# A change to a kernel

A Trainium2 kernel in raw Bass. Each change is traced through the code before it is run; then its result is given, and at the end why.

## The inputs

From the reference program:

~~~python
D_MODEL = 1024
BATCH = 1
SEQ = 128
DEPTH = 2
DEC_BATCH = 1
DEC_SEQ = 512
PAST_LEN = 128
GRID_W = 64
RET_HEADS = 4
RET_DK = 128
RET_DV = 256
RET_QK_W = RET_HEADS * RET_DK
RET_V_W = RET_HEADS * RET_DV
RET_CHUNK = 128
NA_HEADS = 8
NA_DH = 64
NA_W = NA_HEADS * NA_DH
NA_WIN_H = 8
NA_WIN_W = 16
Q_BLOCK = 128
D_FF = -(-8 * D_MODEL // (3 * 256)) * 256
ROPE_BASE = 10000.0
EPS = 1e-6
IN_WIDTHS = (RET_QK_W, RET_QK_W, RET_V_W, RET_V_W, NA_W, NA_W, NA_W)
IN_WIDTH = sum(IN_WIDTHS)
kernel_name = 'hybrid_retention_natten_diffusion_step'
_drawn_inputs = setup_inputs
def setup_inputs(seed: int = 0) -> dict:
    key = jax.random.key(seed)
    ks = jax.random.split(key, 24)
    f32 = jnp.float32
    nrm = lambda k, shape, s: jax.random.normal(k, shape, f32) * s
    gamma0 = 1.0 - 2.0 ** (-5.0 - np.arange(RET_HEADS, dtype=np.float32))
    logit0 = jnp.asarray(np.log(gamma0 / (1.0 - gamma0)), f32)
    return {
        'x_prompt': nrm(ks[0], (BATCH, SEQ, D_MODEL), 1.0),
        'x_sample': nrm(ks[1], (DEC_BATCH, DEC_SEQ, D_MODEL), 1.0),
        'cache_na_k': nrm(ks[2], (DEC_BATCH, DEPTH, PAST_LEN, NA_HEADS, NA_DH), 1.0),
        'cache_na_v': nrm(ks[3], (DEC_BATCH, DEPTH, PAST_LEN, NA_HEADS, NA_DH), 1.0),
        'state_ret': nrm(ks[4], (DEC_BATCH, DEPTH, 2, RET_HEADS, RET_DK, RET_DV), 0.5),
        'c': nrm(ks[5], (DEC_BATCH, D_MODEL), 1.0),
        'c_ctx': nrm(ks[6], (D_MODEL,), 1.0),
        'w_ada': nrm(ks[7], (DEPTH, D_MODEL, 6 * D_MODEL), 0.5 * D_MODEL ** -0.5),
        'b_ada': nrm(ks[8], (DEPTH, 6 * D_MODEL), 0.01),
        'norm_pre_mix': 1.0 + nrm(ks[9], (DEPTH, D_MODEL), 0.05),
        'norm_post_mix': 1.0 + nrm(ks[10], (DEPTH, D_MODEL), 0.05),
        'norm_pre_ffn': 1.0 + nrm(ks[11], (DEPTH, D_MODEL), 0.05),
        'norm_post_ffn': 1.0 + nrm(ks[12], (DEPTH, D_MODEL), 0.05),
        'w_in': nrm(ks[13], (DEPTH, D_MODEL, IN_WIDTH), D_MODEL ** -0.5),
        'ret_decay_logit': logit0[None, None, :] + nrm(ks[14], (DEPTH, 2, RET_HEADS), 0.1),
        'ret_gn_gain': 1.0 + nrm(ks[15], (DEPTH, RET_V_W), 0.05),
        'na_rpb': nrm(ks[16], (DEPTH, NA_HEADS, 2 * NA_WIN_H - 1, 2 * NA_WIN_W - 1), 0.02),
        'w_ret_out': nrm(ks[17], (DEPTH, RET_V_W, D_MODEL), RET_V_W ** -0.5),
        'w_na_out': nrm(ks[18], (DEPTH, NA_W, D_MODEL), NA_W ** -0.5),
        'w_gate': nrm(ks[19], (DEPTH, D_MODEL, 2 * D_MODEL), D_MODEL ** -0.5),
        'w_o': nrm(ks[20], (DEPTH, D_MODEL, D_MODEL), D_MODEL ** -0.5),
        'w_ffn_gate': nrm(ks[21], (DEPTH, D_MODEL, D_FF), D_MODEL ** -0.5),
        'w_ffn_up': nrm(ks[22], (DEPTH, D_MODEL, D_FF), D_MODEL ** -0.5),
        'w_ffn_down': nrm(ks[23], (DEPTH, D_FF, D_MODEL), D_FF ** -0.5),
    }
def setup_inputs(seed=0):
    import zlib
    import numpy as np
    out = dict(_drawn_inputs(seed))
    spreads = {}
    factors = {'norm_post_ffn': 2.787, 'na_rpb': 45.981}
    for name, (base, spread) in spreads.items():
        noise = np.random.default_rng([zlib.crc32(name.encode()), seed]).standard_normal(out[name].shape)
        drawn = base * np.exp(spread * noise) if base else spread * noise
        out[name] = __import__('jax').numpy.asarray(drawn.astype(out[name].dtype))
    for name, factor in factors.items():
        out[name] = (out[name] * factor).astype(out[name].dtype)
    return out
~~~

## The kernel

This version passes the check below. Parts that the changes do not touch are left out, as marked.

~~~python
from contextlib import ExitStack
import numpy as np
import concourse.bass as bass
from concourse import mybir
P = 128
D = 1024
KD = D // P
NS, NP_ = 512, 128
T = NS + NP_
HALF = T // 2
DEPTH = 2
RH, DV = 4, 256
NPAIR = 4
GW, GR = 64, 8
WIN = 16
DFF = 2816
FB = DFF // 256
ADA = 6 * KD
SLAB = 1024
RING, MORE = 4, 4
AHEAD = 3
TILES = T // P
CUT = 3 * P
# ... lines 24 to 32 stand in the diff
BIG = 1e30
# ... lines 34 to 49 left out
DIAG, CTX_DIAG = 384, 896
ORDER = (4, 0, 1, 2, 3)
RELW = 2 * NS
class Tally:
    def __init__(self, step=1):
        self.step, self.count = step, 0
    def add(self, n=1):
# ... lines 57 to 59 left out
class Units(Tally):
# ... lines 61 to 71 left out
    def get(self):
        self.eng.wait_ge(self.ready, self.count + 1)
        return self.tile()
    def release(self, instruction):
        instruction.then_inc(self.free[self.count % 2], 1)
        self.add()
    def wait_released(self, back):
        self.eng.wait_ge(self.free[(self.count - back) % 2], (self.count - back) // 2 + 1)
def build(nc, x_in, w_main, w_first, w_ada, params, decay, state_in, ctx_k, ctx_v, biases, ccol, cvec,
# ... lines 81 to 83 left out
    with ctx:
# ... lines 85 to 105 left out
        rope = fixed("rope", [P, 2, NS])
        rel = fixed("rel", [P, RELW], F16)
        pos = fixed("pos", [P, 2, NS], F16)
# ... lines 109 to 129 left out
        Z = top[0]
# ... lines 131 to 141 left out
        mix = at("mix", [P, TILES, D], Z)
# ... lines 143 to 247 left out
        w_in, w_hi, w_lo = ([sem(f"{n}{i}") for i in range(RING + MORE)] for n in ("w_in", "w_hi", "w_lo"))
# ... lines 249 to 254 left out
        unit_hi, const_in, cv_load, const_set, ada_done, cs_ready, mod_ready = sems("unit_hi const_in cv_load const_set ada_done cs_ready mod_ready")
        ss_ready, rt_ready, rr_ready, xn_ready, xs_ready = sems("ss_ready rt_ready rr_ready xn_ready xs_ready")
        tr_ready, tr_free, hmh_ready, hm_ready, z_ready, zh_ready, hm0_ready = sems("tr_ready tr_free hmh_ready hm_ready z_ready zh_ready hm0_ready")
        wo_done, gm_ready, rows_out, gains_in = sems("wo_done gm_ready rows_out gains_in")
        yv_ready, ysd_ready, yn_scaled, x_saved, x_back = sems("yv_ready ysd_ready yn_scaled x_saved x_back")
# ... lines 260 to 273 left out
        seven_done, seven_copied, seven_added, seven_gate, seven_up = sems("seven_done seven_copied seven_added seven_gate seven_up")
        ws_full, ws_hi, ws_ready, ts_full, ts_hi, ts_ready = sems("ws_full ws_hi ws_ready ts_full ts_hi ts_ready")
# ... lines 276 to 280 left out
        def flat(ap):
            return ap.rearrange("p a b -> p (a b)")
# ... lines 283 to 290 left out
        EARLY, CONSTS = 16 * 4, 16 * 3
# ... lines 292 to 305 left out
        slot, turn_of, prior = [], [], []
# ... lines 307 to 313 stand in the diff
            last[s_] = i
# ... lines 315 to 324 left out
        FIRST_ADA = DEPTH * ADA - 2 * KD - LAST_ADA
        ada_slot, ada_turn, ada_prior = [], [], []
        last, uses = [-1] * ADA_RING, [0] * ADA_RING
        for i in range(DEPTH * ADA - 2 * KD):
            beside = (i if i < FIRST_ADA else i - FIRST_ADA) < HEADS_ADA
            s_ = min(range(2, ADA_RING) if beside else range(ADA_RING), key=lambda n: last[n])
            uses[s_] += 1
            ada_slot.append(s_); ada_turn.append(uses[s_]); ada_prior.append(last[s_])
            last[s_] = i
        @block.tensor
        def _(pe):
# ... lines 336 to 446 left out
            for l in range(DEPTH):
# ... lines 448 to 665 left out
                def down_tile(u, b, t, weights, first, last):
                    for n in range(2):
                        hi, lo = weights[n]
                        for k in range(2):
                            mm = product(u[:, n, :], [m[:, b % 2, k, t * P:(t + 1) * P] for m in (hidh, hidl)],
                                         (hi[:, k, :], lo[:, k, :]), first and k == 0, last and k == 1)
# ... lines 672 to 679 left out
                    downs.add()
# ... lines 681 to 686 stand in the diff
                    t1_, t2_, t3_, t4_ = tsum
                    def quarters(n, w, of):
                        for k in range(4):
                            mm = product(place(r, n), [m[:, k * P:k * P + P] for m in w], [m[:, k, :] for m in of], k == 0, k == 3)
                        mm.then_inc(seven_done, 1)
                    pe.wait_ge(w_lo[slot[i]], turn_of[i])
                    if r:
# ... lines 694 to 700 stand in the diff
                    if r:
                        pe.wait_ge(seven_added, 7 * r - 1)
                    quarters(2, s1, t1_)
                    if r:
# ... lines 705 to 711 stand in the diff
                    quarters(5, a12, b21)
                    pe.wait_ge(seven_added, 7 * r + 2)
# ... lines 714 to 720 stand in the diff
                        for n in range(2):
                            seven((b - SEVEN) * 2 + n)
# ... lines 723 to 725 left out
                for b in range(1, FB - 1):
                    gate_up(b)
                    down(b - 1)
                gate_up(FB - 1)
# ... lines 730 to 732 left out
                for t in range(2):
                    units.append(U.take())
                    U.add()
                    down_tile(units[t], FB - 2, t, weights, True, False)
                pe.wait_ge(hid_ready, downs.value(2) * 2)
                last_weights = [slab(512)[1:] for _ in range(2)]
                for t in range(2):
                    down_tile(units[t], FB - 1, t, last_weights, False, True).then_inc(unit_ready, 1)
                for t in range(2, TILES):
                    u = U.take()
                    down_tile(u, FB - 2, t, weights, True, False)
# ... lines 744 to 749 left out
        def _(sp):
            def weights(i):
                if prior[i] >= 0:
                    sp.wait_ge(*slab_done[prior[i]])
                if i % PER_LAYER == WIDE:
                    l = i // PER_LAYER
# ... lines 756 to 759 left out
                sp.dma_start(raw[slot[i]][:, :], w_main[i]).then_inc(w_in[slot[i]], 16)
# ... lines 761 to 769 left out
        def _(g):
            g.memset(epsc[:, :], EPS).then_inc(const_set, 1)
            g.dma_start(x[:, :, :], x_in).then_inc(x_back, 16)
# ... lines 773 to 780 stand in the diff
                    i = adas.count
                    if ada_prior[i] >= 0:
                        g.wait_ge(ada_done, ada_prior[i] + 1)
                    g.dma_start(ada[ada_slot[i]][:, :], w_ada[i]).then_inc(ada_more[ada_slot[i]], 16)
                    adas.add()
            for l in range(DEPTH):
                if l:
                    g.wait_ge(hm_ready, 4 * l * TILES)
                    g.dma_start(x_keep, x[:, :, :]).then_inc(x_saved, 16)
# ... lines 790 to 792 left out
                for h in range(l * RH, (l + 1) * RH):
# ... lines 794 to 804 stand in the diff
# ... lines 805 to 816 left out
                if l == 0:
                    g.wait_ge(pt_done, 6 * NPAIR)
                    g.wait_ge(av_free, 4 * NPAIR)
                    modulation(8)
# ... lines 821 to 827 left out
# ... lines 828 to 853 stand in the diff
            g.wait_ge(st_saved, 16 * DEPTH * RH)
# ... lines 855 to 859 left out
        def _(act):
            U = Units(act, unit, unit_ready, unit_free)
            slabs, heads, lins, squares, tiles, hids = (Tally() for _ in range(6))
            def split(n=1):
                for _ in range(n):
                    i = slabs.count
                    if i < SLABS:
                        act.wait_ge(w_in[slot[i]], turn_of[i] * 16)
                        act.activation(wh[slot[i]][:, :], raw[slot[i]][:, :], ACT.Copy).then_inc(w_hi[slot[i]], 1)
                        slabs.add()
# ... lines 870 to 900 left out
            act.wait_ge(x_back, 16)
# ... lines 902 to 917 left out
            for c in range(KD):
# ... lines 919 to 926 stand in the diff
                        act.wait_ge(p_full, heads.count * 5)
                    act.activation(dst[:, :], dst[:, :], ACT.Exp)
                    at_f, at_b = (l * 2 * RH + d * RH + h for d in range(2))
                    for d, a_ in enumerate((at_f, at_b)):
                        act.activation(xf[:, d, :], pos[:, d, :], ACT.Exp, scale=lg[:, a_:a_ + 1])
# ... lines 932 to 936 left out
                    for n, (to, sw, scale) in enumerate(((qs, qsw, 1.0), (ks, ksw, K_SCALE))):
                        u = U.get()
                        for of, part in whole(u, to[:, :], l and h == 0):
                            a = act.activation(part, of, ACT.Copy, scale=scale)
                        U.release(a)
# ... lines 942 to 974 left out
                    def gate_c(c):
                        u = U.get()
                        U.release(act.activation(halves(sg[:, c, :]), u[:, :, 0:HALF], ACT.Silu))
# ... lines 978 to 988 left out
# ... lines 989 to 999 stand in the diff
                        act.activation(yrh[:, c, :], yret[:, c, :], ACT.Copy).then_inc(yr_hi, 1)
                head_root()
                for j in range(2):
                    for c in range(4):
                        u = U.get()
                        U.release(act.activation(halves(gate[:, c, :]), u[:, :, 0:HALF], ACT.Copy))
# ... lines 1006 to 1128 left out
                for t in range(TILES + 1):
                    if t == TILES - 1:
                        split(3)
                    if t < TILES:
                        u = U.get()
# ... lines 1134 to 1137 left out
                    if t < TILES:
                        act.wait_ge(xn_ready, 2 * l * TILES + t + 1)
                        root(x[:, t, :], t1[t % 2][:, :], ss2, rt2, t)
# ... lines 1141 to 1147 stand in the diff
                        u = U.get()
                        act.wait_ge(hid_ready, hids.count)
                        for of, part in whole(u, sig[:, :], b == 0 and n == 0):
                            a = act.activation(part, of, ACT.Silu)
                        U.release(a)
                        if more == 4:
                            split()
                        U.add()
                        U.wait_released(1)
                        act.activation(hidh[:, b % 2, n, :], sig[:, :], ACT.Copy).then_inc(hid_hi, 1)
                        hids.add()
                        if more == 4:
                            split()
                        else:
                            if n == 0:
                                token_sums((0, 1))
                            split()
                            if n == 0:
                                token_sums((3,))
                def pair_high(r, part):
                    i = slabs.count
                    if part == 0:
# ... lines 1170 to 1181 stand in the diff
                    act.activation(c1[r % 2][:, :], place(r, 0), ACT.Copy).then_inc(seven_copied, 1)
                def seven_block(b):
                    r = (b - SEVEN) * 2
                    pair_high(r + 1, 0)
                    seven_copy(r)
                    for part in (1, 2):
# ... lines 1188 to 1194 stand in the diff
                    if b == FB - 1:
                        split(2)
                    else:
# ... lines 1198 to 1215 stand in the diff
                            U.release(act.activation(mix[:, t, :], flat(u[:, :, :]), ACT.Copy))
# ... lines 1217 to 1219 left out
                            if t == 2:
# ... lines 1221 to 1228 stand in the diff
                        U.add()
# ... lines 1230 to 1232 left out
                        root(mix[:, t, :], xs[(tiles.count + min(t, 1)) % 2][:, :], ss1, rt1, t)
                    if l == 0 and t >= 1:
                        modulated(t - 1, am1[:, 1], mod[:, 1, SH1:SH1 + KD])
# ... lines 1236 to 1242 stand in the diff
            U = Units(dve, unit, unit_ready, unit_free)
            slabs, heads, lins, roots, hids, tiles, tiles_z, his, adas, layer, lows, merges = (Tally() for _ in range(12))
            def split(n=1):
                for _ in range(n):
                    i = slabs.count
                    if i < SLABS:
                        dve.wait_ge(w_hi[slot[i]], turn_of[i])
                        dve.tensor_tensor(wl[slot[i]][:, :], raw[slot[i]][:, :], f32(wh[slot[i]][:, :]), ALU.subtract)\
                           .then_inc(w_lo[slot[i]], 1)
                        slabs.add()
# ... lines 1253 to 1271 left out
            def add_residual(of, t):
                dve.drain()
                dve.tensor_tensor(x[:, t, :], x[:, t, :], of, ALU.add).then_inc(xn_ready, 1)
# ... lines 1275 to 1324 left out
            def modulation(n):
                for _ in range(n):
                    i = adas.count
                    l, chunk = divmod(i + 2 * KD, ADA)
                    chunk = ADA_ORDER[chunk]
                    dve.wait_ge(ada_more[ada_slot[i]], ada_turn[i] * 16)
                    for which in range(2):
                        dve.drain()
                        a = dve.tensor_tensor_reduce(junk[:, :], ada[ada_slot[i]][:, :], csb[:, which, :], 1.0,
                                                     par[:, l, B_ADA + chunk:B_ADA + chunk + 1], ALU.mult, ALU.add,
                                                     mod[:, l, chunk, which:which + 1])
                    a.then_inc(ada_done, 1)
                    adas.add()
# ... lines 1338 to 1365 left out
                a.then_inc(yn_scaled, 1)
# ... lines 1367 to 1373 stand in the diff
                                                 in1=sg[:, c, 0:NS], op0=ALU.mult, op1=ALU.mult)
                U.release(a)
# ... lines 1376 to 1396 left out
            for c in range(KD + 1):
# ... lines 1398 to 1402 left out
                if c >= 1:
# ... lines 1404 to 1420 stand in the diff
                        dve.tensor_tensor(dst[:, at_:at_ + P], dst[:, at_:at_ + P], ident[:, :], ALU.add)
                    if h:
                        head_scaled()
                    for n, (a, b) in enumerate(((qs, qsw), (ks, ksw))):
# ... lines 1425 to 1430 left out
                        dve.tensor_tensor(a[:, 0:NS], a[:, 0:NS], rope[:, 0, :], ALU.mult)
                        dve.tensor_tensor(b[:, :], b[:, :], rope[:, 1, :], ALU.mult)
# ... lines 1433 to 1440 stand in the diff
                        lo(to[:, :], of[:, :], hi[:, :]).then_inc(qk_ready, 1)
# ... lines 1442 to 1447 left out
                    u = U.get()
                    U.release(lo(vl[:, 0:4, :].rearrange("p (a b) n -> p a (b n)", a=2), u[:, :, :],
                                 vh[:, 0:4, :].rearrange("p (a b) n -> p a (b n)", a=2)))
                    wait_hi()
                    u = U.get()
                    U.release(lo(vl[:, 4, :], u[:, 0, 0:DV], vh[:, 4, :]))
# ... lines 1454 to 1481 left out
                    if h:
                        modulation(1)
# ... lines 1484 to 1493 left out
                modulation(2)
                head_stats()
                head_scaled()
                for j in range(2):
                    for c in range(4):
                        U.add()
                        split()
                        if j == 0 and c == 1:
# ... lines 1502 to 1516 stand in the diff
                    u = U.get()
                    wait_hi()
                    U.release(dve.scalar_tensor_tensor(out=halves(to[:, :]), in0=u[:, :, 0:HALF], scalar=scale,
                                                       in1=f32(halves(hi[:, :])), op0=ALU.mult, op1=ALU.subtract))
                    split(1 if scale != 1.0 else 2)
                for n in range(2):
                    ps = slice(n * 2, n * 2 + 2)
                    wait_hi()
                    u = U.get()
# ... lines 1526 to 1529 left out
                    U.release(a_)
                    wait_hi()
                    u = U.get()
                    U.release(lo(nv[:, 4, ps, 1:3, :], heads_of(u[:, 0, 0:256])[:, 0], nv[:, 4, ps, 0::3, :]))
# ... lines 1534 to 1596 left out
                for J in range(2):
# ... lines 1598 to 1604 left out
                    for c in range(4):
                        dve.drain()
                        u = U.get()
                        U.wait_released(min(c + 2, 4) if J == 0 else 4)
                        U.release(dve.tensor_tensor(halves(mtmp[:, :]), u[:, :, 0:HALF], halves(gate4[:, c, :]), ALU.mult))
# ... lines 1610 to 1612 left out
                        if l == 0 and J == 0 and c in (1, 3):
                            modulation(1)
# ... lines 1615 to 1624 left out
                for t in range(TILES + 1):
                    if t == TILES - 1:
                        split(3)
                    if t < TILES:
# ... lines 1629 to 1635 stand in the diff
                    if t < TILES:
                        scaled(t)
                split()
                h11, h12, h21, h22 = (f32(hmh[:, k:k + 4, h * HALF:h * HALF + HALF]) for k in (0, 4) for h in range(2))
# ... lines 1640 to 1646 stand in the diff
                                     (3, ((h21, full[1], ALU.subtract), (l21, None, ALU.add))))[of:of + 1]:
# ... lines 1648 to 1654 left out
                        dd.then_inc(ts_full, 1)
                        dve.drain()
                def last_sum_of_tokens():
# ... lines 1658 to 1660 left out
                    dve.drain()
# ... lines 1662 to 1668 stand in the diff
                        U.add()
                        if more == 4:
                            split()
                        elif n == 0:
                            sum_of_tokens(0)
                            sum_of_tokens(1)
# ... lines 1675 to 1681 stand in the diff
                            a = dve.tensor_tensor(to, part, to, ALU.mult)
                        U.release(a)
                        hids.add()
                        dve.wait_ge(hid_hi, hids.count)
                        lo(hidl[:, b % 2, n, :], sig[:, :], hidh[:, b % 2, n, :]).then_inc(hid_ready, 1)
                        if more == 4:
                            split()
                        elif n == 0:
                            split()
                            sum_of_tokens(2)
                            low_of_tokens((0, 1))
                        else:
                            split()
# ... lines 1695 to 1701 stand in the diff
                    s1, s2_, s4 = (wwhole[r % 2][:, n, :] for n in range(3))
                    dve.tensor_tensor(s1, a21, a22, ALU.add)
                    dve.tensor_tensor(a21, a11, a21, ALU.subtract)
                    dve.drain()
                    dve.tensor_tensor(s2_, s1, a11, ALU.subtract)
                    dve.drain()
                    dve.tensor_tensor(s4, a12, s2_, ALU.subtract).then_inc(ws_full, 1)
# ... lines 1709 to 1724 stand in the diff
                    dve.tensor_tensor(out, place(r, n), a[:, :], ALU.add).then_inc(seven_added, 1)
                def low_of_hidden(b):
                    for n in range(2):
                        hids.add()
                        dve.wait_ge(hid_hi, hids.count)
                        lo(hidl[:, b % 2, n, :], sigs[n][:, :], hidh[:, b % 2, n, :]).then_inc(hid_ready, 1)
                def seven_block(b):
                    r = (b - SEVEN) * 2
# ... lines 1733 to 1739 stand in the diff
                        seven_add(i, 2, u2, u4[:, :], 1)
                        if g == 1:
                            split()
                        elif b > SEVEN:
                            low_of_hidden(b - 1)
# ... lines 1745 to 1751 left out
                        if g == 1 and b < FB - 1:
                            pair_sums(r + 2)
# ... lines 1754 to 1774 stand in the diff
                            pair_low(0, part)
                        low_of_tokens((2,))
                        pair_sums(1)
# ... lines 1778 to 1801 stand in the diff
                        u = U.get()
                        U.release(dve.tensor_tensor(mix[:, t, :], flat(u[:, :, :]), mix[:, t, :], ALU.add))
                        dve.drain()
                        dve.tensor_tensor(csb[:, t % 2, :], mix[:, t, :], gains[:, 1 if t == TILES - 1 else 0, :], ALU.mult)
                        inverse(rr1, rt1, t)
                        dve.scalar_tensor_tensor(out=x[:, t, :], in0=csb[:, t % 2, :], scalar=rr1[:, t:t + 1], in1=x[:, t, :],
                                                 op0=ALU.mult, op1=ALU.add).then_inc(xn_ready, 1)
                    if l == 0 and t >= 1:
# ... lines 1810 to 1816 stand in the diff
    K, N = w.shape
# ... lines 1818 to 1824 stand in the diff
        a, b = slice(h * P, (h + 1) * P), slice(h * DV, (h + 1) * DV)
        parts += [slabs_of(q[:, a], P), slabs_of(k[:, a], P), slabs_of(v[:, b], 256, 4), slabs_of(g[:, b], P)]
    for j in range(2):
        c = slice(j * 512, (j + 1) * 512)
        parts += [slabs_of(w_gate[:, :D][:, c], P), slabs_of(w_ret_out[:, c], P)]
    for p in range(NPAIR):
        c = slice(p * P, (p + 1) * P)
        parts += [slabs_of(nq[:, c], P), slabs_of(nk[:, c], P)]
        if p == 0:
            parts.append(slabs_of(nv, 256, 4))
    for J in range(2):
        c = slice(J * 512, (J + 1) * 512)
# ... lines 1837 to 1845 stand in the diff
        parts += [gate_up[b], down[b - 1]]
    parts += [gate_up[FB - 1], down[FB - 2], down[FB - 1]]
    return np.concatenate(parts, 0)
# ... lines 1849 to 1863 left out
def constants():
# ... lines 1865 to 1869 left out
    rope = np.stack([np.concatenate([cos, cos]), np.concatenate([-sin, sin])], 1).astype(np.float32)
    p, i, j = np.arange(P)[:, None], np.arange(P)[None, :], np.arange(CTX_DIAG)[None, :]
    rel = np.concatenate([(j % GR - p % GR) * GW + (j // GR - DIAG // GR) - p // GR, i - p], 1).astype(np.float16)
    pos = np.broadcast_to(np.stack([t + 1, NS - t])[None], (P, 2, NS)).astype(np.float16)
    zpos = np.concatenate([P - 1 - p, p], 1).astype(np.float32)
    return dict(rope=rope, rel=rel, pos=pos, zpos=zpos, ident=np.eye(P, dtype=np.float32))
def kernel(**inputs):
# ... lines 1877 to 1880 left out
# ... lines 1881 to 1887 stand in the diff
# ... lines 1888 to 1890 left out
    arrays["decay"] = np.broadcast_to(v["ret_decay_logit"].reshape(1, -1), (P, DEPTH * 2 * RH))
    arrays["state"] = v["state_ret"][0].transpose(0, 2, 3, 1, 4).reshape(DEPTH * RH, P, 2, DV)
# ... lines 1893 to 1898 left out
    outs = {"x_out": (P, TILES, D), "k_out": (DEPTH * NPAIR, P, P), "v_out": (DEPTH, P, NS), "state_out": (DEPTH * RH, P, 2, DV)}
# ... lines 1900 to 1905 left out
    args.append(nc.dram_tensor("x_keep", (P, TILES, D), F32, kind="Internal").ap())
# ... lines 1907 to 1915 left out
~~~

## The check

Each version is built for the chip and then run in the instruction-level simulator with its race detector on. The run must end, and the outputs must be finite and agree with the reference within bounds. A version can fail by a data race, a semaphore race, a deadlock, NaN or inf, wrong values, a read of memory that it has not written, or a refusal by the build. The simulator fills memory that was never written with NaN and refuses most reads of bytes that still belong to an earlier tile.

## Change 1, to the kernel above

~~~diff
--- before.py
+++ after.py
@@ -24,9 +24,11 @@
 PER_LAYER = 138
 SLABS = DEPTH * PER_LAYER
 NARROW, WIDE, W_O, LAST = 46, 56, 64, 130
+TURNED = {39: 0, 40: 3, 41: 2, PER_LAYER + 39: 1, PER_LAYER + 40: 2, PER_LAYER + 41: 3}
 ADA_RING = 4
-HEADS_ADA, LAST_ADA = 15, 32
+HEADS_ADA, LAST_ADA = 17, 32
 SEVEN, SIX = 2, 6
+SEVENS = 2 * (FB - SEVEN)
 EPS = 1e-6
 K_SCALE = P ** -0.5
 Q_SCALE = 64 ** -0.5
@@ -307,7 +309,7 @@
         last, uses = [-1] * (RING + MORE), [0] * (RING + MORE)
         for i in range(SLABS):
             j = i % PER_LAYER
-            may = range(SIX) if i // PER_LAYER == DEPTH - 1 and j >= 4 + W_O + KD else range(2) if NARROW <= j < WIDE else range(2, RING) if NARROW - 2 <= j < NARROW else range(RING) if j < WIDE or LAST <= j < LAST + 4 else range(RING, RING + MORE) if j >= LAST - 2 else range(RING + MORE)
+            may = (TURNED[i],) if i in TURNED else range(SIX) if j >= 4 + W_O + KD else range(2) if NARROW - 4 <= j < NARROW - 2 or NARROW <= j < WIDE else range(2, RING) if NARROW - 2 <= j < NARROW else range(RING) if j < WIDE else range(RING + MORE)
             s_ = min(may, key=lambda n: (last[n], n < RING))
             uses[s_] += 1
             slot.append(s_); turn_of.append(uses[s_]); prior.append(last[s_])
@@ -681,6 +683,7 @@
                 def seven(r):
                     i = slabs.count
                     slabs.add(2)
+                    r += l * SEVENS
                     (a11, a12), (s3, a22) = ([tuple(m[slot[i + n]][:, h * 512:h * 512 + 512] for m in (wh, wl)) for h in range(2)] for n in range(2))
                     s1, s2_, s4 = (tuple(m[:, n, :] for m in wsum[r % 2]) for n in range(3))
                     b11, b21, b22 = ([m[:, k:k + 4, h * HALF:h * HALF + HALF] for m in (hmh, hml)] for k, h in ((0, 0), (4, 0), (4, 1)))
@@ -694,7 +697,7 @@
                         pe.wait_ge(seven_added, 7 * r - 4)
                     quarters(0, a11, b11)
                     pe.wait_ge(ws_ready, r + 1)
-                    pe.wait_ge(ts_ready, 2)
+                    pe.wait_ge(ts_ready, 4 * l + 2)
                     if r:
                         pe.wait_ge(seven_added, 7 * r - 2)
                     quarters(1, s2_, t2_)
@@ -705,7 +708,7 @@
                         pe.wait_ge(seven_added, 7 * r)
                     quarters(3, s4, b22)
                     pe.wait_ge(w_lo[slot[i + 1]], turn_of[i + 1])
-                    pe.wait_ge(ts_ready, 4)
+                    pe.wait_ge(ts_ready, 4 * l + 4)
                     pe.wait_ge(seven_copied, r + 1)
                     quarters(4, s3, t3_)
                     pe.wait_ge(seven_added, 7 * r + 1)
@@ -714,7 +717,7 @@
                     quarters(6, a22, t4_)
                     slab_done.extend([(seven_done, 7 * (r + 1))] * 2)
                 def gate_up(b):
-                    if l < DEPTH - 1 or b < SEVEN:
+                    if b < SEVEN:
                         for _ in range(4):
                             column()
                     else:
@@ -773,8 +776,10 @@
             for to, of in ((lt[:, 5, :], decay), (ident[:, :], ident_in), (par[:, :, :], params), (zpos[:, :], zpos_in)):
                 g.dma_start(to, of).then_inc(early_in, 16)
             g.wait_ge(first_in[KD - 1], 16)
-            for to, of in ((rel[:, :], rel_in), (pos[:, :, :], pos_in), (rope[:, :, :], rope_in)):
-                g.dma_start(to, of).then_inc(const_in, 16)
+            def constants_of_heads():
+                for to, of in ((rel[:, :], rel_in), (pos[:, :, :], pos_in), (rope[:, :, :], rope_in)):
+                    g.dma_start(to, of).then_inc(const_in, 16)
+            constants_of_heads()
             adas = Tally()
             def modulation(n):
                 for _ in range(n):
@@ -794,11 +799,11 @@
                     g.wait_ge(s0_ready, h)
                     g.dma_start(s0r[:, :, :], state_in[h]).then_inc(s0_in, 16)
                     if h % RH:
-                        modulation(HEADS_ADA // (RH - 1))
+                        modulation(7 if h % RH == 1 else 5)
                     g.wait_ge(st_ready, h + 1)
                     g.dma_start(state_out[h], st[:, :, :]).then_inc(st_saved, 16)
                 g.wait_ge(yret_ready, (l + 1) * RH)
-                modulation((FIRST_ADA - 18 if l == 0 else LAST_ADA) - HEADS_ADA)
+                modulation((FIRST_ADA - 14 if l == 0 else LAST_ADA) - HEADS_ADA)
                 g.wait_ge(merged_ready, l * 2 * KD + KD)
                 g.dma_start(cvr[:, :], ctx_v[l]).then_inc(cv_in, 16)
                 g.dma_start(ckr[:, :, :], ctx_k[l]).then_inc(ck_in, 16)
@@ -828,26 +833,26 @@
                 g.wait_ge(merged_ready, l * 2 * KD + 2 * KD)
                 gains_on_all(0)
                 if l:
-                    g.wait_ge(x_saved, l * 16)
+                    g.wait_ge(x_saved, l * (TILES + 1) * 16)
                 last_slab = l * PER_LAYER + W_O + KD - 1
                 g.wait_ge(w_in[slot[last_slab]], turn_of[last_slab] * 16)
                 g.dma_start(x[:, :, :], x_keep if l else x_in).then_inc(x_back, 16)
-                if l == DEPTH - 1:
-                    for t in range(TILES):
-                        g.wait_ge(xn_ready, 2 * l * TILES + t + 1)
-                        g.dma_start(x_keep[:, t, :], x[:, t, :]).then_inc(x_saved, 16)
-                    g.wait_ge(x_saved, l * 16 + TILES * 16)
+                for t in range(TILES):
+                    g.wait_ge(xn_ready, 2 * l * TILES + t + 1)
+                    g.dma_start(x_keep[:, t, :], x[:, t, :]).then_inc(x_saved, 16)
+                g.wait_ge(x_saved, (l * (TILES + 1) + TILES) * 16)
                 g.wait_ge(hm_ready, (2 * l + 1) * 2 * TILES)
-                if l == DEPTH - 1:
-                    last_gate = (FB - SEVEN) * 2 - 2
-                    g.wait_ge(seven_done, 7 * (last_gate + 1))
                 if l == 0:
-                    modulation(10)
+                    modulation(6)
                     g.wait_ge(ada_done, FIRST_ADA)
+                last_gate = (l + 1) * SEVENS - 2
+                g.wait_ge(seven_done, 7 * (last_gate + 1))
                 gains_on_all(1)
-                if l == DEPTH - 1:
-                    g.wait_ge(seven_done, 7 * (last_gate + 1) + 3)
-                    g.dma_start(x[:, :, :], x_keep).then_inc(x_back, 16)
+                g.wait_ge(seven_done, 7 * (last_gate + 1) + 3)
+                g.dma_start(x[:, :, :], x_keep).then_inc(x_back, 16)
+                if l < DEPTH - 1:
+                    g.wait_ge(seven_done, 7 * (l + 1) * SEVENS)
+                    constants_of_heads()
             for t in range(TILES):
                 g.wait_ge(xn_ready, 3 * TILES + t + 1)
                 g.dma_start(x_out[:, t, :], x[:, t, :]).then_inc(y_saved, 16)
@@ -919,8 +924,8 @@
                 act.wait_ge(z_ready, c + 1)
                 act.activation(hmh[:, c, :], xt[:, c, :], ACT.Copy).then_inc(zh_ready, 1)
             split(2)
-            act.wait_ge(const_in, CONSTS)
             for l in range(DEPTH):
+                act.wait_ge(const_in, (l + 1) * CONSTS)
                 for h in range(RH):
                     act.wait_ge(dst_ready, heads.count + 1)
                     if heads.count:
@@ -989,11 +994,11 @@
                     act.activation(st[:, :, :], tp[1][:, :].rearrange("p (d n) -> p d n", d=2), ACT.Copy).then_inc(st_ready, 1)
                     u = U.get()
                     U.release(act.activation(y[:, 4, :], u[:, 0, 0:DV], ACT.Copy))
-                    u = U.get()
-                    U.release(act.activation(y[:, 0:4, :], u[:, :, :].rearrange("p a (b n) -> p (a b) n", b=2), ACT.Copy))
                     if h == 0:
                         act.wait_ge(csb_in, (l + 1) * 16)
                         act.activation(csb[:, :, :], csb[:, :, :], ACT.Silu).then_inc(cs_ready, 1)
+                    u = U.get()
+                    U.release(act.activation(y[:, 0:4, :], u[:, :, :].rearrange("p a (b n) -> p (a b) n", b=2), ACT.Copy))
                     heads.add()
                 def high_parts(of):
                     for c in of:
@@ -1141,7 +1146,7 @@
                 split()
                 def token_sums(of):
                     for n in of:
-                        act.wait_ge(ts_full, (0, 1, 3, 2)[n] + 1)
+                        act.wait_ge(ts_full, 4 * l + (0, 1, 3, 2)[n] + 1)
                         act.activation(tsum[n][0], whole_sums[n], ACT.Copy).then_inc(ts_hi, 1)
                 def gate_up(b, more=4):
                     for n in range(2):
@@ -1170,12 +1175,13 @@
                         act.wait_ge(w_in[slot[i]], turn_of[i] * 16)
                         act.activation(wh[slot[i]][:, :], raw[slot[i]][:, :], ACT.Copy).then_inc(w_hi[slot[i]], 1)
                     elif part == 1:
-                        act.wait_ge(ws_full, r + 1)
+                        act.wait_ge(ws_full, l * SEVENS + r + 1)
                         act.activation(wh[slot[i + 1]][:, :], raw[slot[i + 1]][:, :], ACT.Copy).then_inc(w_hi[slot[i + 1]], 1)
                     else:
                         act.activation(wsum[r % 2][0][:, :, :], wwhole[r % 2][:, :, :], ACT.Copy).then_inc(ws_hi, 1)
                         slabs.add(2)
                 def seven_copy(r):
+                    r += l * SEVENS
                     act.wait_ge(seven_done, 7 * r + 1)
                     if r >= 2:
                         act.wait_ge(seven_added, 7 * (r - 2) + 6)
@@ -1188,7 +1194,7 @@
                         pair_high(r + 1, part)
                     split(2)
                     for n in range(2):
-                        act.wait_ge(seven_added, 7 * r + 7)
+                        act.wait_ge(seven_added, 7 * (l * SEVENS + r) + 7)
                         a = act.activation(sigs[n][:, :], sigs[n][:, :], ACT.Silu)
                     a.then_inc(seven_gate, 1)
                     seven_copy(r + 1)
@@ -1198,18 +1204,18 @@
                         for part in (0, 1):
                             pair_high(r + 2, part)
                     for n in range(2):
-                        act.wait_ge(seven_up, r + n + 1)
+                        act.wait_ge(seven_up, l * SEVENS + r + n + 1)
                         act.activation(hidh[:, b % 2, n, :], sigs[n][:, :], ACT.Copy).then_inc(hid_hi, 1)
                         hids.add()
                     if b < FB - 1:
                         pair_high(r + 2, 2)
                 gate_up(0)
                 for b in range(1, FB):
-                    if l < DEPTH - 1 or b < SEVEN:
-                        gate_up(b, 2 if l == DEPTH - 1 and b == SEVEN - 1 else 4)
+                    if b < SEVEN:
+                        gate_up(b, 2 if b == SEVEN - 1 else 4)
                     else:
                         seven_block(b)
-                    if l == DEPTH - 1 and b == SEVEN - 1:
+                    if b == SEVEN - 1:
                         pair_high(0, 0)
                         for t in range(TILES):
                             u = U.get()
@@ -1221,8 +1227,6 @@
                                 token_sums((2,))
                     elif b < FB - 1:
                         U.add(TILES)
-                        if l < DEPTH - 1:
-                            split(2)
                 act.activation(flag_a[:, :], epsc[:, :], ACT.Sqrt)
                 for t in range(TILES + 1):
                     if t < TILES:
@@ -1236,7 +1240,7 @@
                     if l == 0 and t < TILES:
                         act.wait_ge(xn_ready, TILES + t + 1)
                         root(x[:, t, :], mix[:, t, :], ss2, rt2, t)
-                    if l == 0 and t in (2, 3, 4):
+                    if l == 0 and t in (2, 3, 5):
                         split()
         @block.vector
         def _(dve):
@@ -1367,7 +1371,7 @@
             def head_norm(h):
                 u = U.get()
                 if h == 0 and layer.count:
-                    dve.wait_ge(x_saved, layer.count * 16)
+                    dve.wait_ge(x_saved, layer.count * (TILES + 1) * 16)
                 gain = [par[:, layer.count, GN + h * 2 + c:GN + h * 2 + c + 1] for c in range(2)]
                 for c in range(2):
                     a = dve.scalar_tensor_tensor(out=yret[:, h * 2 + c, 0:NS], in0=u[:, c, :], scalar=gain[c],
@@ -1404,17 +1408,18 @@
                     dve.wait_ge(zh_ready, c)
                     lo(hml[:, c - 1, :], xt[:, c - 1, :], hmh[:, c - 1, :]).then_inc(hm0_ready, 1)
             split(2)
-            dve.wait_ge(const_in, CONSTS)
             for l in range(DEPTH):
+                dve.wait_ge(const_in, (l + 1) * CONSTS)
                 for h in range(RH):
                     at_f, at_b = (l * 2 * RH + d * RH + h for d in range(2))
                     dve.tensor_scalar(dst[:, :], rel[:, :], nlg[:, at_b:at_b + 1], None, ALU.mult)
                     dve.drain()
                     dve.scalar_tensor_tensor(out=dst[:, :], in0=rel[:, :], scalar=lg[:, at_f:at_f + 1], in1=dst[:, :],
                                              op0=ALU.mult, op1=ALU.min).then_inc(dst_ready, 1)
-                    if h >= 2:
+                    if h == 1:
+                        dve.wait_ge(cs_ready, l + 1)
+                    if h:
                         modulation(2)
-                    if h:
                         head_stats()
                     dve.wait_ge(dexp_ready, heads.count + 1)
                     for at_ in (DIAG, CTX_DIAG):
@@ -1433,8 +1438,6 @@
                         dve.drain()
                         dve.tensor_tensor(a[:, 0:NS], a[:, 0:NS], b[:, :], ALU.add).then_inc(roped, 1)
                         if h and n == 0:
-                            if h == 1:
-                                dve.wait_ge(cs_ready, l + 1)
                             modulation(1)
                     for n, (to, of, hi) in enumerate(((ql, qs, qh), (kl, ks, kh))):
                         dve.wait_ge(qk_hi, heads.count * 2 + n + 1)
@@ -1502,15 +1505,15 @@
                             head_norm(RH - 1)
                             dve.wait_ge(st_saved, heads.count * 16)
                             low_parts(range(KD))
-                        elif j or c:
-                            modulation(2 if (j, c) in ((0, 3), (1, 0)) or l == 1 and j == 1 and c < 3 else 1)
+                        elif j or c >= 2:
+                            modulation(((0, 0, 1, 2), (2, 1, 2, 1))[j][c] if l == 0 else 1)
                     for c in range(4):
                         u = U.get()
                         dve.wait_ge(gate_ready, l * 2 + j + 1)
                         U.release(dve.tensor_tensor(halves(merged[:, j * 4 + c, :]), u[:, :, 0:HALF], halves(gate[:, c, :]), ALU.mult))
                         split()
                         if c < 3 or j == 0:
-                            modulation(1)
+                            modulation(2 if l == 0 and j and c == 1 else 1)
                 dve.drain()
                 dve.memset(flag[:, :], 0.0).then_inc(merged_ready, KD)
                 for to, hi, scale in ((nqk[0][1], nqk[0][0], -Q_SCALE), (nqk[0][3], nqk[0][2], 1.0)):
@@ -1629,7 +1632,7 @@
                         u = U.get()
                         dve.wait_ge(gains_in, (2 * l + 1) * 16)
                         U.release(residual(flat(u[:, :, :]), t1[t % 2][:, :], t))
-                        dve.wait_ge(x_back, (l + 2) * 16)
+                        dve.wait_ge(x_back, (2 * l + 2) * 16)
                         add_residual(t1[t % 2][:, :], t)
                     if t >= 1:
                         modulated(t - 1, am2[:, l], mod[:, l, SH2:SH2 + KD])
@@ -1640,7 +1643,7 @@
                 l11, l12, l21, l22 = (f32(hml[:, k:k + 4, h * HALF:h * HALF + HALF]) for k in (0, 4) for h in range(2))
                 def sum_of_tokens(of):
                     if of == 0:
-                        dve.wait_ge(x_saved, (l + TILES) * 16)
+                        dve.wait_ge(x_saved, (l * (TILES + 1) + TILES) * 16)
                     full = whole_sums
                     for n, steps in ((0, ((h12, h11, ALU.subtract), (l12, None, ALU.add), (l11, None, ALU.subtract))),
                                      (1, ((h22, full[0], ALU.subtract), (l22, None, ALU.add))),
@@ -1662,7 +1665,7 @@
                     dve.tensor_tensor(l_, h, l_, ALU.add).then_inc(ts_full, 1)
                 def low_of_tokens(of):
                     for n in of:
-                        dve.wait_ge(ts_hi, (0, 1, 3, 2)[n] + 1)
+                        dve.wait_ge(ts_hi, 4 * l + (0, 1, 3, 2)[n] + 1)
                         lo(tsum[n][1], whole_sums[n], tsum[n][0]).then_inc(ts_ready, 1)
                 def gate_up(b, more=4):
                     for n in range(2):
@@ -1675,7 +1678,7 @@
                         else:
                             low_of_tokens((3,))
                         if l == 0:
-                            modulation((1, 3)[n] if b == 0 else (2, 2)[n] if b == 1 else 0)
+                            modulation(3 if b == 0 else 0)
                         u = U.get()
                         U.wait_released(1)
                         for part, to in whole(u, sig[:, :], b == 0 and n == 0):
@@ -1695,7 +1698,7 @@
                 def pair_sums(r):
                     i = l * PER_LAYER + 4 + W_O + KD + 6 * (SEVEN - 1) + 6 * (r // 2) + 2 * (r % 2)
                     if r >= 2:
-                        dve.wait_ge(seven_done, 7 * (r - 1))
+                        dve.wait_ge(seven_done, 7 * (l * SEVENS + r - 1))
                     for n in range(2):
                         dve.wait_ge(w_in[slot[i + n]], turn_of[i + n] * 16)
                     (a11, a12), (a21, a22) = ([raw[slot[i + n]][:, h * 512:h * 512 + 512] for h in range(2)] for n in range(2))
@@ -1709,16 +1712,17 @@
                 def pair_low(r, part):
                     i = slabs.count
                     if part < 2:
-                        dve.wait_ge(ws_full, r + 1)
+                        dve.wait_ge(ws_full, l * SEVENS + r + 1)
                         j = slot[i + part]
                         dve.wait_ge(w_hi[j], turn_of[i + part])
                         lo(wl[j][:, :], raw[j][:, :], wh[j][:, :]).then_inc(w_lo[j], 1)
                     else:
-                        dve.wait_ge(ws_hi, r + 1)
+                        dve.wait_ge(ws_hi, l * SEVENS + r + 1)
                         hi, low = wsum[r % 2]
                         lo(low[:, :, :], wwhole[r % 2][:, :, :], hi[:, :, :]).then_inc(ws_ready, 1)
                         slabs.add(2)
                 def seven_add(r, n, a, out, after=None):
+                    r += l * SEVENS
                     dve.wait_ge(seven_done, 7 * r + n + 1)
                     if after is not None and 7 * r + after:
                         dve.wait_ge(seven_added, 7 * r + after)
@@ -1733,7 +1737,7 @@
                     for part in (0, 1):
                         pair_low(r + 1, part)
                     for g, (i, to) in enumerate(((r, sigs), (r + 1, (usum[:, 0:T], usum[:, T:])))):
-                        dve.wait_ge(seven_copied, i + 1)
+                        dve.wait_ge(seven_copied, l * SEVENS + i + 1)
                         seven_add(i, 1, c1[i % 2], u2[:, :], 0)
                         if g == 0:
                             pair_low(r + 1, 2)
@@ -1754,21 +1758,19 @@
                         elif g == 1:
                             split(2)
                         seven_add(i, 6, u3, to[1][:, 0:HALF], 5)
-                    dve.wait_ge(seven_gate, r // 2 + 1)
-                    dve.wait_ge(seven_added, 7 * r + 14)
+                    dve.wait_ge(seven_gate, (l * SEVENS + r) // 2 + 1)
+                    dve.wait_ge(seven_added, 7 * (l * SEVENS + r) + 14)
                     for n in range(2):
                         dve.tensor_tensor(sigs[n][:, :], usum[:, n * T:n * T + T], sigs[n][:, :], ALU.mult).then_inc(seven_up, 1)
                 gate_up(0)
                 for b in range(1, FB):
-                    if l == 0 and b == 1:
-                        modulation(2)
                     if l == 0 and b == FB - 1:
                         scales_mix(1)
-                    if l < DEPTH - 1 or b < SEVEN:
-                        gate_up(b, 2 if l == DEPTH - 1 and b == SEVEN - 1 else 4)
+                    if b < SEVEN:
+                        gate_up(b, 2 if b == SEVEN - 1 else 4)
                     else:
                         seven_block(b)
-                    if l == DEPTH - 1 and b == SEVEN - 1:
+                    if b == SEVEN - 1:
                         pair_sums(0)
                         last_sum_of_tokens()
                         for part in range(3):
@@ -1778,24 +1780,16 @@
                         U.add(TILES)
                         continue
                     if b == FB - 1:
-                        if l == DEPTH - 1:
-                            low_of_hidden(b)
+                        low_of_hidden(b)
                         break
                     for t in range(TILES):
                         u = U.get()
-                        if b == 1:
-                            U.release(dve.tensor_copy(mix[:, t, :], flat(u[:, :, :])))
-                        else:
-                            U.release(dve.tensor_tensor(mix[:, t, :], flat(u[:, :, :]), mix[:, t, :], ALU.add))
-                        if l == DEPTH - 1:
-                            if t == 3:
-                                pair_sums((b + 1 - SEVEN) * 2 + 1)
-                            if t in (0, 1, 2):
-                                pair_low((b + 1 - SEVEN) * 2, t)
-                        elif t in (1, 3):
-                            split()
-                if l == DEPTH - 1:
-                    dve.wait_ge(x_back, (l + 3) * 16)
+                        U.release(dve.tensor_tensor(mix[:, t, :], flat(u[:, :, :]), mix[:, t, :], ALU.add))
+                        if t == 3:
+                            pair_sums((b + 1 - SEVEN) * 2 + 1)
+                        if t in (0, 1, 2):
+                            pair_low((b + 1 - SEVEN) * 2, t)
+                dve.wait_ge(x_back, (2 * l + 3) * 16)
                 dve.wait_ge(gains_in, (2 * l + 2) * 16)
                 for t in range(TILES + 1):
                     if t < TILES:
@@ -1810,7 +1804,7 @@
                         modulated(t - 1, am1[:, 1], mod[:, 1, SH1:SH1 + KD])
                     if l == 0 and t < TILES:
                         scaled(t)
-                    if l == 0 and t in (2, 3, 4):
+                    if l == 0 and t in (2, 3, 5):
                         split()
                 layer.add()
 def slabs_of(w, cols, rows=KD):
@@ -1818,7 +1812,7 @@
     return w.reshape(K // P // rows, rows, P, N // cols, cols).transpose(3, 0, 2, 1, 4).reshape(-1, P, rows * cols)
 def feature_major(v):
     return np.swapaxes(v.reshape(*v.shape[:-1], KD, P), -1, -2)
-def main_slabs(last, w_in, w_gate, w_ret_out, w_na_out, w_o, w_fg, w_fu, w_fd):
+def main_slabs(w_in, w_gate, w_ret_out, w_na_out, w_o, w_fg, w_fu, w_fd):
     q, k, v, g, nq, nk, nv = np.split(w_in, np.cumsum([512, 512, 1024, 1024, 512, 512]), axis=1)
     parts = []
     for h in range(RH):
@@ -1837,9 +1831,8 @@
         parts += [slabs_of(w_gate[:, D:][:, c], P), slabs_of(w_na_out[:, c], 256, 4)]
     parts.append(slabs_of(w_o, D, 1))
     gate_up = [np.concatenate([slabs_of(w[:, b * 256:(b + 1) * 256], P)[[i]] for i in range(2) for w in (w_fg, w_fu)]) for b in range(FB)]
-    if last:
-        for b in range(SEVEN, FB):
-            gate_up[b] = gate_up[b][[0, 2, 1, 3]]
+    for b in range(SEVEN, FB):
+        gate_up[b] = gate_up[b][[0, 2, 1, 3]]
     down = [slabs_of(w_fd[b * 256:(b + 1) * 256], 512, 2) for b in range(FB)]
     parts.append(gate_up[0])
     for b in range(1, FB - 1):
@@ -1881,7 +1874,7 @@
     by_column = v["x_sample"][0].reshape(GR, GW, D).transpose(1, 0, 2).reshape(NS, D)
     arrays["x"] = np.concatenate([by_column, v["x_prompt"][0]], 0).reshape(TILES, P, D).transpose(1, 0, 2)
     arrays["w_main"] = np.concatenate(
-        [main_slabs(l == DEPTH - 1, *(v[n][l] for n in ("w_in", "w_gate", "w_ret_out", "w_na_out", "w_o", "w_ffn_gate", "w_ffn_up", "w_ffn_down")))
+        [main_slabs(*(v[n][l] for n in ("w_in", "w_gate", "w_ret_out", "w_na_out", "w_o", "w_ffn_gate", "w_ffn_up", "w_ffn_down")))
          for l in range(DEPTH)], 0)
     arrays["w_first"] = v["w_ada"][0][:, :2 * D].reshape(KD, P, 2 * D)
     arrays["w_ada"] = np.concatenate([v["w_ada"][l].T.reshape(ADA, P, D)[ADA_ORDER] for l in range(DEPTH)], 0)[2 * KD:]
~~~

### Trace

1. Hunks, in order.
- Constants: `TURNED` pins six slabs, `HEADS_ADA` goes 15→17, `SEVENS = 2 * (FB - SEVEN)` = 18.
- `may`: a new slot choice for the weight slabs.
- Tensor queue: `seven` offsets `r` by `l * SEVENS`, `ts_ready` by `4 * l`, and both layers take the seven path.
- GpSimd: `constants_of_heads`, ada loads regrouped, `x_saved`/`x_back` now cycle in each layer.
- Scalar: `const_in` per layer, the csb Silu moved earlier, offsets on `ts_full`, `ws_full`, `seven_*`.
- Vector: `modulation` calls regrouped, `x_saved`/`x_back` waits rescaled, last-layer conditions removed.
- Host: `main_slabs` reorders gate/up for both layers.

2. Seven counters. Layer 0 does r = 0..17, so `seven_done` ends at 7*18 = 126. In layer 1 the first product uses r = 18, and `if r:` now waits for `seven_added` values such as 7*18-4 = 122, all reached in layer 0. `wsum[r % 2]` keeps its parity because 18 is even. `place(r, n)` is left out, so its bank choice is not visible. Scalar `seven_copy(0)` in layer 1 waits for 127, the first increment of r = 18. `seven_gate` is one per block: 9 per layer, and `(18 + r) // 2 + 1` starts at 10. `seven_up` is two per block: 18 per layer, matching `l * SEVENS + r + n + 1`.

3. Token sums. Four `ts_full` increments per layer; `4 * l + (0, 1, 3, 2)[n] + 1` gives 1..4, then 5..8. `ts_ready` follows the same count.

4. `x_saved` and `x_back`. Layer 0 saves five tiles: 5*16 = 80. Layer 1 first saves the whole x: 96 = `l * (TILES + 1) * 16`. Its five tiles then end at 176 = (6 + 5)*16, the value waited for. `x_back`: initial 16, layer 0 gives 32 and 48, layer 1 gives 64 and 80. Vector waits for (2l+2)*16 = 32, 64 and (2l+3)*16 = 48, 80. These agree.

5. `const_in`. Each call adds 48 = `CONSTS`. The layer-1 reload follows `seven_done` = 126, and both Scalar and Vector wait for 96. Whether the overlaid Vector reads are finished rests on the layout, which is left out.

6. Ada loads on GpSimd. FIRST_ADA = 96 - 16 - 32 = 48. Layer 0: heads 7+5+5 = 17, then 48-14-17 = 17, then 8, then 6, total 48. Layer 1: 17, then 32-17 = 15, total 32. All 80 are loaded.

7. Does Vector consume the same number? Old printed layer 0: heads: 2 at h = 2, 3 gives 4, after rope 3, at the end of the head 3; `modulation(2)` makes 12. In the j/c loop, (0,1) takes the first branch, so the `elif` gives 1+2+2+1+1+1 = 8; the inner loop gives 7; J gives 2; gate_up gives 4+4 and the b == 1 line 2. Total 39. New layer 0: heads 6+3+3+2 = 14; the table gives 1+2+2+1+2+1 = 9; inner 4 + (1+2+1) = 8; J 2; gate_up(0) 3+3 = 6. Total 39. The nine remaining calls stand in lines left out and are unchanged; layer 0 balances at 48.

8. The same for layer 1. Old printed: 12 in the heads and after; the j/c loop gives 1, 2, then 2, 2, 2, 1 = 10; inner 7. Total 29, so at most three come from unprinted lines, because an 81st call would index past `ada_slot`. New: 14 in the heads; `if l == 0 else 1` gives one at (0,2), (0,3) and each of the four at j = 1, that is 6; inner 7. Total 27. Layer 1 falls by two while the loads stay at 32.

9. Could the grouping hide a compensation? The load groups check it. Old after-heads loads were 32-15 = 17 = 10+7. New after-heads loads are 32-17 = 15, while the Vector calls there are 6+7 = 13. The old heads had 15 loads for 12 printed calls, so three unprinted ones fit, and the new 17 for 14 fits with the same three. Layer 0's second group agrees too: 9+8 = 17. Only layer 1's second group is short. A remainder-taking call in the lines left out cannot be seen, and none is assumed.

10. Does the shortage stop the run? `g.wait_ge(ada_done, ada_prior[i] + 1)` holds a load only for an earlier use of its slot. With four slots the last priors lie a few chunks back, below 78, so the printed waits can pass. The wait for `FIRST_ADA` is 48 and is met. No printed line waits for `ada_done` = 80.

11. What depends on the missing calls? `modulation` is the printed writer of `mod[:, l, chunk, which:which + 1]`, through the output of `tensor_tensor_reduce`. With `adas.count` ending at 78, the two chunks for i = 78 and 79, the last two of layer 1 in `ADA_ORDER`, are never written, for both values of `which`. Six groups of eight chunks make the shift, scale and gate vectors, so these are two feature blocks of one of them. Layer 1 reads such entries in the scale preparation. Unwritten bytes hold NaN, and multiplication or addition carries it into x. The two last ada transfers are also no longer waited for by Vector; whether their slots are overlaid is not printed.

12. The moved Silu. `csb` is activated before the y copy, and Vector's wait `cs_ready >= l + 1` moves ahead of the first modulation at h == 1. It waits for the h == 0 Silu, which needs `csb_in` and not the h == 1 work; no cycle appears in the printed lines.

13. Slots and host order. `prior[i]` and `turn_of[i]` are computed from the same table, so a pinned slot still waits for its predecessor's `slab_done`. Both layers swap the middle slabs for b ≥ 2, matching the pair products.

14. Weighing: the shifted counters agree. The shortage of two modulations in layer 1 does not depend on the schedule. It should leave two chunks of `mod` as NaN, which would spread to the output. Less certain alternatives are a report of the unwritten read itself, or a race on the unawaited ada slots.

Verdict before the run: it produces NaN or inf (chance of passing: 22 in 100).

### Result

The version read memory that it had not written, or went out of bounds.

~~~text
RuntimeError: Attempt to read data for sbuf tensor mod_74 (id: 32) accessed memory that's partially uninitialized
~~~

## Trying a fix

Steps 8 and 11 found this fault: `mod_74` (id 32) is the simulator's name for `mod`, whose chunks for i = 78 and 79 layer 1 leaves unwritten. A repair owes two calls to layer 1's `elif j or c >= 2` branch, whose replacement arm `else 1` dropped them.

~~~diff
--- before.py
+++ after.py
@@ -1507,5 +1507,5 @@
                             low_parts(range(KD))
                         elif j or c >= 2:
-                            modulation(((0, 0, 1, 2), (2, 1, 2, 1))[j][c] if l == 0 else 1)
+                            modulation(((0, 0, 1, 2), (2, 1, 2, 1))[j][c] if l == 0 else 2 if (j, c) in ((0, 3), (1, 0)) else 1)
                     for c in range(4):
                         u = U.get()
~~~

Layer 1's branch now makes 1+2+2+1+1+1 = 8 calls. With the inner 7 that is 15, the group `LAST_ADA - HEADS_ADA` that GpSimd loads after `yret_ready`, so the count reaches 80 before `merged_ready`. Layer 0 keeps its 48. The split rests on three likely calls in left-out head lines. The remaining risk is a hidden race, above all where `constants_of_heads` reloads after the seven path, whose layout is not printed. Chance of passing: 77 in 100.

The patched version passed the check.

The pass confirms that two more calls in layer 1 close the shortage, with likely three calls in left-out head lines; the patched version was not run on a chip. The patch cures the fault and gives up no part of the change. In full, the arm took four chunks from layer 1's branch, ten to six, and the printed head lines gave two back, twelve to fourteen. The feared race at `constants_of_heads` did not show.

## Why change 1 failed

The rule comes from the message: for most reads in this check, SBUF bytes must be written before they are read. Before the change it held because the chunks that Vector reduced in each layer added up to the chunks that GpSimd loaded, 48 and then 32. In layer 0 the line `g.wait_ge(ada_done, FIRST_ADA)` waits for the 48; no printed line waits for the 80 that layer 1 must reach.

A chip would be harmed too, since by the code these modulation values are never computed and whatever SBUF holds would be used (not run).

The trace in hindsight. The verdict was right that the version fails, and steps 8 and 11 decided it: 29 falls to 27, and the last two chunks of `mod` stay unwritten. Recounted, layer 0 has 39 in the printed lines before and after, the loads are 17 + 17 + 8 + 6 = 48 and 17 + 15 = 32, and the seven, `x_saved` and `x_back` counts hold.

Step 14 is false in "should leave two chunks of `mod` as NaN, which would spread to the output": the simulator refused the partially uninitialized read, which the step had put among the "less certain alternatives". Step 11's "multiplication or addition carries it into x" and the verdict of NaN or inf fall with it, since the run stopped at the read.

Step 9's three calls in lines left out were inferred; the patched version's pass at 29 + 3 = 32 supports them. Which vector the two chunks belong to rests on `ADA_ORDER`, left out, so step 11's "one of them" stays open, as does the reading instruction.

To carry over. When a change moves calls that advance a running index between places and layers, add up the calls per layer against the items loaded; a shortfall that no wait notices leaves the last entries without their write, and where nothing wrote them before, this check stops at most reads of them.
